# A change to a kernel

A Trainium2 kernel in raw Bass. Each change is traced through the code before it is run; then its result is given, and at the end why.

## The inputs

From the reference program:

~~~python
D_MODEL = 2048
BATCH = 1
SEQ = 256
DEPTH = 1
MIX_WIDTH = D_MODEL
POOL_WIDTH = MIX_WIDTH // 2
RWKV_WIDTH = MIX_WIDTH - POOL_WIDTH
POOL_WINDOWS = (2, 4, 8, 16)
N_POOL_GROUPS = len(POOL_WINDOWS)
POOL_GROUP = POOL_WIDTH // N_POOL_GROUPS
HEAD_SIZE = 64
N_RWKV_HEADS = RWKV_WIDTH // HEAD_SIZE
D_DECAY_LORA = 64
D_AAA_LORA = 64
D_MV_LORA = 32
D_GATE_LORA = 160
D_FF = 4 * D_MODEL
D_PLE = 256
NORM_EPS = 1e-6
GN_EPS = 64e-5
SHIFT_WIDTH = 3 * RWKV_WIDTH + D_DECAY_LORA + D_AAA_LORA + D_GATE_LORA
IN_WIDTH = POOL_WIDTH + SHIFT_WIDTH
GLA_HEADS = 4
GLA_DK = D_MODEL // 16
GLA_DV = D_MODEL // 8
GLA_GATE_RANK = 16
GLA_GATE_TAU = 16.0
GLA_CHUNK = 64
CONV_WIDTH = 4
NSA_HEADS = 8
NSA_KV_HEADS = 2
NSA_GROUP = NSA_HEADS // NSA_KV_HEADS
NSA_HEAD_DIM = 128
CMP_BLOCK = 32
CMP_STRIDE = 16
CMP_HIDDEN = 128
SEL_BLOCK = 64
SEL_TOPK = 16
WINDOW = 512
Q_BLOCK = 128
D_FF_2 = -(-8 * D_MODEL // (3 * 256)) * 256
EPS = 1e-6
NEG = -1e30
GLA_QK = GLA_HEADS * GLA_DK
def setup_inputs(seed=0):
    out = dict(first_inputs(seed))
    for name, value in second_inputs(seed + 1).items():
        if name != "x":
            out[name + "_2"] = value
    return out
def setup_inputs(seed=0):
    import zlib
    import numpy as np
    out = dict(_drawn_inputs(seed))
    spreads = {}
    factors = {'attn_norm': 3.089,
     'k_k': 6.054,
     'gn_g': 6.863,
     'gn_b': 6.575,
     'mlp_norm': 2.685,
     'ple_norm': 174.383,
     'attn_norm_g_2': 4.241,
     'gla_gate_w2_2': 3.24,
     'gla_gate_b_2': 64.0,
     'gla_norm_g_2': 6.719,
     'nsa_q_norm_g_2': 8.0,
     'nsa_kc_norm_g_2': 200.0,
     'nsa_ks_norm_g_2': 26.646,
     'nsa_kw_norm_g_2': 23.585,
     'cmp_k_pos_2': 8.0,
     'cmp_v_pos_2': 22.983,
     'ffn_norm_g_2': 12.669}
    for name, (base, spread) in spreads.items():
        noise = np.random.default_rng([zlib.crc32(name.encode()), seed]).standard_normal(out[name].shape)
        drawn = base * np.exp(spread * noise) if base else spread * noise
        out[name] = __import__('jax').numpy.asarray(drawn.astype(out[name].dtype))
    for name, factor in factors.items():
        out[name] = (out[name] * factor).astype(out[name].dtype)
    return out
~~~

## The kernel

This version passes the check below. Parts that the changes do not touch are left out, as marked.

~~~python
from contextlib import ExitStack
import numpy as np
import concourse.bass as bass
from concourse import mybir
F32 = mybir.dt.float32
ALU = mybir.AluOpType
ACT = mybir.ActivationFunctionType
AX = mybir.AxisListType.X
P = 128
T = 256
TT = T // P
D = 2048
KT = D // P
# ... lines 14 to 18 left out
HM = RW // P
C = 64
NCH = T // C
KAPPA = float(np.exp(-0.5))
GN_EPS = 64e-5
LEVELS = (2, 4, 8, 16, 32)
# ... lines 25 to 32 left out
def constants():
# ... lines 34 to 40 left out
    c["levels"] = np.concatenate([((q // b) % 2 == 1) & (j // b == q // b - 1) for b in LEVELS], 1)
    c["level1"] = (j % 2 == 1) & (q == j - 1)
    c["eye64"] = q == j
# ... lines 44 to 59 left out
    parts, at = constants(), 0
# ... lines 61 to 65 left out
         ("mu_shift", 26), ("mu_tail", 1), ("pool_scale", 8), ("w0", 8)],
        [("a0", 8), ("k_k", 8), ("k_a", 8), ("r_k", 8), ("gla_conv_w_2", 64), ("gla_gate_b_2", 4),
         ("gla_norm_g_2", 2), ("nsa_q_norm_g_2", 1), ("nsa_kc_norm_g_2", 1), ("nsa_ks_norm_g_2", 1),
         ("nsa_kw_norm_g_2", 1), ("gn_g", 8), ("gn_b", 8)]]
COL = {}
for _t, _rows in enumerate(ROWS):
    _at = P * _t
    for _n, _r in _rows:
        COL[_n] = _at
        _at += _r
    assert _at <= P * (_t + 1)
# ... lines 77 to 84 stand in the diff
    go_ready gs_ready gqk_ready gk_turned gv_ready pos_loaded xc_ready on_ready on_turned nsq_ready k_sums
    hid_ready cmp_ready nk_ready on_read sc_read sc_ready kc_squared cs_read cs_ready att_out pt_copied
    prob_ready pt_ready pt_used gla_low ffn2_silu ffn2_mul ffn2_low act_step norm_mean norm_root
    w_high x0_loaded x1_loaded n1_dve n1_act x1_high in_high wag_shifted lc_ready sd_ready gn_var gn_root
    pool_out mixed_high mixed conv_done la_soft gd_ready gexp_ready level_diff level_exp gout_ready
    k_var k_root gla_high max_ready exp_done att_high dve_step x_high bonus_done ffn1_high fing_loaded
    wag_loaded0 wag_loaded1 glamask_loaded ffn2_high pool_step w_loaded0 w_loaded1 w_loaded2 w_loaded3
    chunk_summed chunk_scaled rs_ready rb_turned ffn2_scaled lr_ready
"""
def build(nc, inp, consts, out):
# ... lines 95 to 98 left out
        at = nc.sbuf_base - 4 * int(np.prod(shape[1:]))
# ... lines 100 to 105 left out
        if ap.tensor.name == "arena":
# ... lines 107 to 129 left out
    arena = sbuf("arena", [P, NA], *R32_AT)
    PS = ctx.enter_context(nc.psum_tensor("PS", [P, 8, 512], F32))
    S = {n: ctx.enter_context(nc.semaphore(n)) for n in SIGNALS.split()}
    def con(name):
        at, n = CONST_AT[name]
# ... lines 135 to 153 left out
    ident, tri, eye64 = con("ident"), con("tri"), con("eye64")
    pair = [PS[:, 0:2, :], PS[:, 2:4, :]]
    def half(g):
        return pair[g].rearrange("p b (f t) -> p (b f) t", f=2)
    def out_rows(g):
        return pair[g].rearrange("p b (h t) -> p h b t", h=2)
    def by_half(a):
        return a.rearrange("p (h b) t -> p h b t", h=2)
    def unit_at(s, j):
        return ring[:, s, 2048 * j:2048 * (j + 1)]
    def half_at(s, q):
        return ring[:, s, 1024 * q:1024 * (q + 1)]
    def slot(s):
# ... lines 167 to 172 stand in the diff
    Z = area(0, 27, ZW)
    zr, zk, zv = (Z[:, 8 * i:8 * i + 8, 1:ZW] for i in range(3))
    B = 27 * ZW
    tmp1, tmp2, lw, ga, kk = (area(B + 2048 * i, HM, T) for i in range(5))
    AR_AT = B + 5 * 2048
    AR = area(AR_AT, HM, NCH, P)
    BK = area(AR_AT + 4096, HM, NCH, P)
    SD_AT = AR_AT + 8192
    PEND = area(SD_AT + 512, HM, NCH)
    ZSB = area(SD_AT + 544, HM, C)
    prow = area(AR_AT + 5120, 2, P)
    wag = area(AR_AT, KT, 288)
    G = area(B, HM, 2, NCH, P)
    DTi = area(AR_AT + 4096, HM, NCH, C)
    Di = area(AR_AT + 6144, HM, NCH, C)
    Fi = area(B + 4 * 2048, HM, NCH, C)
# ... lines 189 to 203 left out
    INV = (2, 3, 0, 1)
# ... lines 205 to 235 left out
    def high_home(n, i, j):
# ... lines 237 to 240 left out
        elif n >= N_F2:
# ... lines 242 to 244 left out
        elif N_GLA <= n < N_KCVC:
            return area(GLAW_AT + 2080 * j + GLA, 2048)
        elif N_GATE <= n < N_GLA:
# ... lines 248 to 263 left out
    WD = [area(1024 + 1024 * i, GH, T) for i in range(2)]
# ... lines 265 to 268 left out
    CV = area(GC + 4096, 16, T)
# ... lines 270 to 287 left out
    GDEC = small[:, 8:8 + GH * NCH].rearrange("p (h c) -> p h c", h=GH)
# ... lines 289 to 341 left out
    def _(sp):
# ... lines 343 to 348 left out
        def k_halves(n, name, c0, nc=CW, k0=0, nk=KT // 2, i=None, per=2, step=0, k_step=0):
            w = W[name].rearrange("(k p) n -> p k n", p=P)
            dsts, srcs = [], []
            for h in range(2):
                m = nk if isinstance(nk, int) else nk[h]
                first = nk if isinstance(nk, int) else nk[0]
                ks = slice(k0 + h * first, k0 + h * first + m) if i is None or not k_step else \
                    slice(i * k_step + k0 + h * first, i * k_step + k0 + h * first + m)
                cs = slice(c0, c0 + nc) if i is None or not step else slice(i * step + c0, i * step + c0 + nc)
# ... lines 358 to 360 left out
        def column_halves(n, name, c0, i=None, per=2, step=0):
            w = W[name].rearrange("(k p) n -> p k n", p=P)
            dsts, srcs = [], []
            for h in range(2):
                at = c0 + h * CW // 2
                dsts.append(ring[:, n % 2, 4096 * h:4096 * (h + 1)].rearrange("p (k n) -> p k n", k=KT))
                srcs.append(w[:, :, slice(at, at + CW // 2) if i is None else slice(i * step + at, i * step + at + CW // 2)])
# ... lines 368 to 379 left out
        for t, rows in enumerate(ROWS):
            at = 0
            for name, n in rows:
# ... lines 383 to 385 left out
                elif name == "mu_tail":
                    dst, src = prow[at:at + 1, t, 0:32], W["mu_shift"][26 * P:].unsqueeze(0)
                elif name == "r_k":
                    src = W["r_k"].rearrange("(r e) c -> r (e c)", e=2)
                elif name == "gla_conv_w_2":
# ... lines 391 to 421 left out
        sp.wait_ge(S["s_ready"], NCH - 1)
# ... lines 423 to 460 left out
    def _(pe):
# ... lines 462 to 473 left out
        def three(dst, weights, tokens, first, last, early=False):
            (wh, wl), (xh, xl) = weights, tokens
            for q, (w, x) in enumerate(((wh, xh), (wh, xl), (wl, xh))):
                mm = pe.matmul(dst, r32(w, early), r32(x, early), start=first and q == 0, stop=last and q == 2)
            return mm
        def split_rows(n, g, tokens, i=None, per=2, fresh=None):
            xh, xl = tokens
            for j in range(4):
# ... lines 482 to 486 left out
                for f in range(2):
                    for k in range(8):
                        if fresh and j == 1 and f == 0 and k in (4, 6):
                            pe.wait_ge(S["x_low"], XSPLIT[fresh] + 5 + k // 2)
                        c = slice(f * P, (f + 1) * P)
# ... lines 492 to 509 left out
        def split_tokens(n, out, xh, xl, i=None, per=2, units=UNITS[4], ready=None, after=None):
            for q, j in enumerate(units):
# ... lines 512 to 515 left out
                for k in range(4):
                    for t in range(TT):
                        x, tok = 4 * q + k, slice(t * P, (t + 1) * P)
# ... lines 519 to 559 left out
        def split_kr(n):
            pe.wait_ge(S["z_copied"], n)
            for j in range(4):
# ... lines 563 to 568 left out
                for f in range(2):
                    for k in range(8):
                        c = slice(f * P, (f + 1) * P)
# ... lines 572 to 574 left out
        def heads(lhs, rhs):
            for m in range(HM):
                mm = pe.matmul(PS[:, 4 + m // 2, m % 2 * T:(m % 2 + 1) * T], lhs(m), rhs(m), start=True, stop=True)
# ... lines 578 to 591 left out
        pe.wait_ge(S["rkr_ready"], 1)
# ... lines 593 to 595 left out
        pe.wait_ge(S["bk_ready"], 1)
        pe.wait_ge(S["head_acts"], 5)
        for g in range(2 * (NCH - 1)):
            c, m0 = g // 2, g % 2 * 4
            if g >= 4:
                pe.wait_ge(S["bk_copied"], g - 3)
            for m in range(4):
                mm = pe.transpose(PS[:, 4 + g % 4, m * P:(m + 1) * P], BK[:, m0 + m, c, :], ident)
            mm.then_inc(S["bk_turned"], 1)
        pe.wait_ge(S["ar_ready"], 1)
        pe.wait_ge(S["z_copied"], 7)
        def chunk_scores(m):
            if m == 1:
                pe.wait_ge(S["z_copied"], 8)
            if m >= 2:
                pe.wait_ge(S["score_masked"], 2 * m - 2)
            for c in range(NCH):
                for e in range(2):
                    mm = pe.matmul(PS[:, (2 * m + e + 2) % 4, c * P:(c + 1) * P], BK[HALF[e], m, c, :], AR[HALF[e], m, c, :],
                                   start=True, stop=True)
                    if c == NCH - 1:
                        mm.then_inc(S["score_ready"], 1)
        def pool_tile(q, half):
            u = 24 + q
            if half == 0:
                pe.wait_ge(S["in_low"], u + 1)
                if q < 2:
                    pe.wait_ge(S["bk_copied"], 2 * (NCH - 1))
                elif q != 5:
# ... lines 625 to 631 left out
        def pool_half(x):
            pool_tile(2 + x // 2, x % 2)
        for m in range(HM):
            chunk_scores(m)
            if m % 2:
                pool_tile(m // 4, m // 2 % 2)
        def inverse_group(g, bank, lhs, rhs):
            for m in range(2 * g, 2 * g + 2):
                for c in range(NCH):
                    for e in range(2):
                        h = HALF[e]
# ... lines 643 to 684 stand in the diff
            return PS[HALF[c % 2], 4 + 2 * (c // 2) + e, m * C:(m + 1) * C]
        def state_part(c):
            for m in range(HM):
                for e in range(2):
                    pe.matmul(y_out(c, e, m), AR[HALF[e], m, c, C:P], SD[c % 2][HALF[e], m, :], start=(m == 0), stop=False)
        def chunk_part(c):
            for m in range(HM):
                for e in range(2):
                    mm = pe.matmul(y_out(c, e, m), G[:, m, e, c, C:P], UV(c)[:, m, e, :], start=False, stop=(m == HM - 1))
            mm.then_inc(S["y_ready"], 1)
        for c in range(NCH):
            pe.wait_ge(S["s_placed0"], c + 1)
            pe.wait_ge(S["s_placed1"], c + 1)
            if c == 2:
                pe.wait_ge(S["v_placed"], c + 1)
            for m in range(HM):
                for e in range(2):
                    mm = pe.matmul(PS[HALF[e], 0, m * C:(m + 1) * C], G[:, m, e, c, 0:C], UV(c)[:, m, e, :],
                                   start=True, stop=True)
            mm.then_inc(S["zc_ready"], 1)
            if 0 < c < NCH - 1:
                chunk_part(c - 1)
            if c == 2:
                pe.wait_ge(S["v_placed"], NCH)
            state_part(c)
            pe.wait_ge(S["zc_copied"], c + 1)
            for m in range(HM):
                for e in range(2):
                    mm = pe.matmul(PS[HALF[e], 1, m * C:(m + 1) * C], DTi[HALF[e], m, c, :], ZSB[HALF[e], m, :],
                                   start=True, stop=True)
            mm.then_inc(S["u_ready"], 1)
            if c < 3:
                pool_half(6 + 2 * c)
            pe.wait_ge(S["u_placed0"], c + 1)
            pe.wait_ge(S["u_placed1"], c + 1)
            if c < NCH - 1:
# ... lines 721 to 725 left out
                pool_half(7 + 2 * c)
                if c < 2:
                    if c == 0:
                        pe.wait_ge(S["z_copied"], 13)
                    turn_v(c + 2)
                else:
                    chunk_part(c)
        chunk_part(NCH - 1)
# ... lines 734 to 814 left out
        def half_unit(n, q):
# ... lines 816 to 819 left out
            for f in range(2):
                c = slice(f * P, (f + 1) * P)
                for k in range(4):
                    dst, x = pair[g][:, f, h * T:(h + 1) * T], (XH[:, k0 + k, :], actT[:, k0 + k, :])
                    first, last = k0 + k == 0, k0 + k == KT - 1
                    if n in (N_KSVS, N_KWVW) and h == 1:
                        mm = three(dst, (x[0][:, c], x[1][:, c]), (wh[:, k, :], wl[:, k, :]), first, last)
                    else:
                        mm = three(dst, (wh[:, k, c], wl[:, k, c]), x, first, last)
# ... lines 829 to 847 left out
        def gla_scores(n):
            lhs, rhs = (CV[:, 4:8, :], CV[:, 0:4, :]) if n == 0 else (WD[(n - 1) % 2],) * 2
# ... lines 850 to 857 left out
            for c in range(NCH):
                for h in range(GH):
                    at = (h * TT + c // 2) * C
                    mm = pe.matmul(PS[HALF[c % 2], 4 + n % 4, at:at + C], lhs[:, h, c * C:(c + 1) * C],
# ... lines 862 to 877 left out
        def scan_step(c):
# ... lines 879 to 894 left out
            if c < NCH - 1:
# ... lines 896 to 971 left out
        scan_step(NCH - 1)
# ... lines 973 to 975 left out
        pe.wait_ge(S["gs_step"], GH * (NCH - 1))
# ... lines 977 to 983 left out
        def first_half(*qs):
            for q in qs:
# ... lines 986 to 994 left out
                for k in range(2):
                    for t in range(TT):
                        x, tok = 2 * (q % 4) + k, slice(t * P, (t + 1) * P)
# ... lines 998 to 1058 left out
        for c in range(4):
# ... lines 1060 to 1062 left out
            for j in (2 * (c % 2), 2 * (c % 2) + 1):
                pe.wait_ge(S["w_low"], split_count(n, j))
                wh, wl = (a.rearrange("p (k n) -> p k n", k=4) for a in (high_home(n, i, j), unit_at(n % 2, j)))
                for k in range(4):
                    for t in range(TT):
                        x, tok = 8 + j % 2 * 4 + k, slice(t * P, (t + 1) * P)
# ... lines 1069 to 1101 left out
    def _(act):
# ... lines 1103 to 1107 left out
        def copy(dst, src, scale=1.0):
            return act.activation(dst, src, ACT.Copy, scale=scale)
# ... lines 1110 to 1124 left out
        def tokens_high(p, gain, c):
            banks = 2 if p == "n4" else 4
            for j in (2 * c, 2 * c + 1):
                act.wait_ge(S["norm_turned"], KT // 2 * NORMS[p] + j + 1)
                for q in range(2):
                    k = 2 * j + q
                    by = gain4[:, k:k + 1] if p == "n4" else col(gain, k)
                    ins = copy(r32(TOK[p][0][:, k, :]), PS[:, 8 - banks + j % banks, q * T:(q + 1) * T], by)
# ... lines 1133 to 1136 left out
        def high(n, js, i=None, per=2, units=UNITS[4], free=False):
            for j in js:
# ... lines 1139 to 1143 left out
                copy(r32(high_home(n, i, j)), unit_at(n % 2, j)).then_inc(S["w_high"], counts(units, j))
# ... lines 1145 to 1147 left out
        for j in range(1, KT // 2, 2):
            act.wait_ge(S["norm_turned"], j + 1)
            for q in range(2):
                k = 2 * j + q
                ins = copy(actT[:, k, :], PS[:, j, q * T:(q + 1) * T], gain1[:, k:k + 1])
# ... lines 1153 to 1155 left out
        for h in range(2):
            act.wait_ge(S["n1_dve"], 6 + h)
            copy(r32(XH1[h]), XN1[:, h, :].rearrange("p (k t) -> p k t", k=8)).then_inc(S["x1_high"], 1)
        def high1(n, *js):
            for j in js:
# ... lines 1161 to 1164 left out
                copy(r32(high_at(u), True), unit_at(1, j)).then_inc(S["in_high"], 1)
        high1(1, 0, 1)
        act.wait_ge(S["side_turned"], 2)
        copy(pcol[:], PS[:, 5, 0:2 * P]).then_inc(S["z_copied"], 1)
# ... lines 1169 to 1176 left out
        def z_out(n):
            act.wait_ge(S["w_used"], used(n))
            at = (8, 12, 0, 4, 16, 20)[n - N_KRV]
            for i in range(4):
                z, mu = pair[n % 2][:, i % 2, i // 2 * T:(i // 2 + 1) * T], col("mu_shift", at + i)
                copy(Z[:, at + i, 1:ZW], z, omu[:, at + i:at + i + 1])
                ins = copy((VM if at < 16 else tmp1)[:, (at + i) % 8, :], z, mu)
# ... lines 1184 to 1194 left out
        act.wait_ge(S["shifted"], 1)
        for m in range(HM):
            copy(kk[:, m, :], zk[:, m, :], col("k_k", m))
# ... lines 1198 to 1220 left out
        act.wait_ge(S["ar_ready"], 1)
        copy(kk.rearrange("p m t -> p (m t)"), banks4).then_inc(S["head_acts"], 1)
        high1(6, 3)
        high1(7, 0)
        for g in range(2 * (NCH - 1)):
            c, m0 = g // 2, g % 2 * 4
            act.wait_ge(S["bk_turned"], g + 1)
            copy(BKtok(c)[:, m0:m0 + 4, :], PS[:, 4 + g % 4, :].rearrange("p (m j) -> p m j", m=4)).then_inc(S["bk_copied"], 1)
        def pool_in(q):
            act.wait_ge(S["w_used"], used(N_POOL + q // 4, unit=q % 4 + 1))
            copy(ZP[:, q, 16:PW], PS[:, pool_bank(q), 0:T]).then_inc(S["z_copied"], 1)
        z_out(6)
        high1(7, 1)
# ... lines 1234 to 1242 stand in the diff
                h = HALF[1 - e]
                ins = copy(UV(c)[h, :, e, :], PS[h, 4 + c, :].rearrange("p (m i) -> p m i", m=HM))
            ins.then_inc(S["v_placed"], 1)
        high1(7, 3)
# ... lines 1247 to 1253 stand in the diff
        place_v(1)
        pool_in(4)
        high1(8, 2)
        def group_root(t):
            act.wait_ge(S["gn_var"], t + 1)
            act.activation(gns, gnv, ACT.Sqrt).then_inc(S["gn_root"], 1)
        def mixer_high(q):
            copy(r32(XH[:, 4 * q:4 * q + 4, :]), actT[:, 4 * q:4 * q + 4, :]).then_inc(S["mixed_high"], 1)
        def pool_scaled(h):
            act.wait_ge(S["w_used"], used(N_SMALL, unit=1 + 3 * h))
            for m in range(4 * h, 4 * h + 4):
                copy(actT[:, m, :], PS[:, m // 2, m % 2 * T:(m % 2 + 1) * T], col("pool_scale", m)).then_inc(S["pool_out"], 1)
            act.wait_ge(S["pool_out"], 4 * h + 4)
            mixer_high(h)
        def gate_out(h):
            act.wait_ge(S["w_used"], used(N_SMALL, unit=2 + h))
            copy(GT[:, 4 * h:4 * h + 4, :].rearrange("p m t -> p (m t)"), banks4[:, 1024 * h:1024 * (h + 1)])\
                .then_inc(S["gate_copied"], 1)
        for c in range(NCH):
            act.wait_ge(S["u_ready"], c + 1)
            copy(UV(c)[LO, :, 0, :], PS[LO, 1, :].rearrange("p (m i) -> p m i", m=HM)).then_inc(S["u_placed0"], 1)
            if c < 3:
                pool_in(5 + c)
            if c < NCH - 1:
                act.wait_ge(S["sd_ready"], c + 1)
                copy(UV(c + 1)[LO, :, 0, :], SD[(c + 1) % 2][LO]).then_inc(S["s_placed0"], 1)
# ... lines 1280 to 1283 left out
            elif c == 2:
                group_root(0)
            if c % 2:
                t = c // 2
                act.wait_ge(S["y_ready"], c + 1)
                copy(Ytok[:, t, :].rearrange("p (m e i) -> p e m i", m=HM, e=2),
# ... lines 1290 to 1306 left out
        for i in range(F1_PARTS):
            for c in range(8):
# ... lines 1309 to 1313 left out
                if i == F1_PARTS - 1:
                    if c == 0:
                        act.wait_ge(S["side_turned"], 3)
                        copy(pT.rearrange("p k t -> p (k t)"), PS[:, 4, :]).then_inc(S["side_copied"], 1)
# ... lines 1318 to 1338 left out
        def high_half(n, *qs):
            for q in qs:
# ... lines 1341 to 1344 left out
                elif q % 2:
# ... lines 1346 to 1348 left out
                copy(r32(HIH[q % 4]), half_at(n % 2, q)).then_inc(S["w_high"], 1)
# ... lines 1350 to 1362 left out
        def values_out(n):
            act.wait_ge(S["groups_read"], 10 + n - N_KSVS)
            for t in range(TT):
                ins = copy(VSW[:, n - N_KSVS, t], pair[n % 2][:, t, T:2 * T], rs_n4[:, t:t + 1])
# ... lines 1367 to 1376 left out
        copy(r32(SWH), SW).then_inc(S["w_high"], 1)
# ... lines 1378 to 1399 left out
        lbc = LB.rearrange("p h (c j) -> p h c j", c=NCH)
# ... lines 1401 to 1418 left out
        def v_copy(t):
            act.wait_ge(S["gv_turned"], t + 1)
            copy(VTOK[:, t, :], PS[:, 4 + 2 * t:6 + 2 * t, :].rearrange("p b n -> p (b n)")).then_inc(S["gkv_copied"], 1)
        def o_copy(t):
            act.wait_ge(S["go_ready"], 2 * t + 2)
            copy(OT[:, t, :], PS[:, 4:6, :].rearrange("p b n -> p (b n)")).then_inc(S["o_copied"], 1)
        act.wait_ge(S["gk_turned"], 1)
        copy(KTOK.rearrange("p t h d -> p (t h d)"), PS[:, 6:8, :].rearrange("p b n -> p (b n)")).then_inc(S["gkv_copied"], 1)
# ... lines 1427 to 1431 left out
        for i in range(2):
            copy(XC[i][:, :, 30:31], PS[:, 2, i * CB:(i + 1) * CB].unsqueeze(2)).then_inc(S["side_copied"], 1)
# ... lines 1434 to 1438 left out
        def high_first(*qs):
            for q in qs:
# ... lines 1441 to 1445 left out
                elif q < 4:
                    act.wait_ge(S["on_read"], 4)
                elif q % 2:
# ... lines 1449 to 1451 left out
                copy(r32(HIO[q % 4]), half_at(n % 2, q % 8)).then_inc(S["w_high"], 1)
# ... lines 1453 to 1459 left out
        def attention_high(t, kv):
            k = 8 + kv * GRP
            copy(r32(XH2[:, k:k + GRP, t * P:(t + 1) * P]), PS[:, kv, :].rearrange("p (h t) -> p h t", h=GRP))\
# ... lines 1463 to 1469 left out
        for i in range(4):
            act.wait_ge(S["on_read"], i + 1)
            copy(r32(XH2[:, 2 * i:2 * i + 2, :]), actT[:, 2 * i:2 * i + 2, :]).then_inc(S["gla_high"], 1)
        act.wait_ge(S["w_used"], used(N_CMP))
        for i in range(2):
            link(copy(HB[i][:, 0:1], PS[:, 3, i * 31 + 30:i * 31 + 31]))
# ... lines 1476 to 1481 left out
        copy(VCMP.rearrange("p v d -> p (v d)"), PS[0:NB, 3, P:P + KVH * DH]).then_inc(S["side_copied"], 1)
# ... lines 1483 to 1499 left out
        for kv in range(KVH):
            for s, kt in [(s, kt) for s in range(2) for kt in range(TT)] + [(2, 0)]:
                act.wait_ge(S["pt_ready"], g + 1)
                act.wait_ge(S["pt_used"], g - 3)
                if s == 2:
                    ins = copy(PTC[g % 4], PS[0:NB, PT_BANKS[g % 4], :])
                else:
                    ins = copy(PTR[g % 4], PS[:, PT_BANKS[g % 4], :])
# ... lines 1508 to 1516 left out
        for c in range(4):
# ... lines 1518 to 1521 left out
            elif c == 2:
                high(N_F2, (0, 1))
        high(N_F2, (2,))
        def ffn2_part(n0, groups, i=None, last=False):
            plan = [UNITS[4]] * (2 * groups) + [UNITS[groups]] * 4 + [UNITS[4]]
            for c, (units, after) in enumerate(zip(plan, plan[1:])):
# ... lines 1528 to 1532 left out
                if not (last and c == len(plan) - 2):
# ... lines 1534 to 1539 left out
        ffn2_part(N_F2 + F2_PARTS * F2_N, F2_LAST, last=True)
    @block.vector
    def _(v):
# ... lines 1543 to 1551 left out
        def rms(p, to):
            v.wait_ge(S["chunk_summed"], SUMMED[p])
            link(v.tensor_reduce(ss, chunk_sums, AX, ALU.add))
            return root(p, v.tensor_scalar(ms, ss, 1.0 / D, EPS, ALU.mult, ALU.add), to)
# ... lines 1556 to 1558 left out
        def copy_rows(n, rows=RB):
            v.wait_ge(S["rb_turned"], n)
            link(v.tensor_copy(rows, PS[:, 4, 0:T]))
        def times_rows(dst, src, rows=RB):
            by = rows[0:dst.shape[0]]
# ... lines 1564 to 1582 left out
        def add_out(w, g, at, by=None):
            v.wait_ge(S["w_used"], w)
            if by is None:
                ins = v.tensor_tensor(xs[:, :, at], pair[g], xs[:, :, at], ALU.add)
            else:
                for t in range(TT):
                    ins = v.scalar_tensor_tensor(xs[:, t, at], pair[g][:, t], by[:, t:t + 1], xs[:, t, at], ALU.mult, ALU.add)
            ins.then_inc(S["sum_step"], 1)
        def columns(c):
            return slice(CW * c, CW * (c + 1))
# ... lines 1593 to 1601 left out
        link(v.tensor_tensor_reduce(out=XN1[:, 1, :], in0=xs[:, 1, :], in1=xs[:, 1, :], scale=1.0, scalar=0.0,
                                    op0=ALU.mult, op1=ALU.add, accum_out=ss[:, 1:2]))
        v.wait_ge(S["chunk_summed"], SUMMED["n1"])
        link(root("n1", v.tensor_scalar(ms, ss, 1.0 / D, EPS, ALU.mult, ALU.add), rs))
# ... lines 1606 to 1611 left out
        def low1(n, *js):
            for j in js:
                u = 4 * (n - N_KRV) + j
                v.wait_ge(S["in_high"], u + 1)
                w = unit_at(1, j)
                v.tensor_tensor(r32(w), w, high_of(high_at(u), True), ALU.subtract).then_inc(S["in_low"], 1)
# ... lines 1618 to 1621 left out
        low1(1, 0, 1)
# ... lines 1623 to 1626 left out
        v.tensor_scalar(omu, pcol[:, mu:mu + 24], -1.0, 1.0, ALU.mult, ALU.add)
# ... lines 1628 to 1632 left out
        for q, n in ((0, P), (1, P), (2, 32)):
            z = Z[0:n, 24 + q, 1:ZW]
            ins = v.scalar_tensor_tensor(z, DIF[0:n, q, :], pcol[0:n, mu + 24 + q:mu + 25 + q], z, ALU.mult, ALU.add)
        ins.then_inc(S["wag_shifted"], 1)
        v.wait_ge(S["wag_shifted"], 1)
        def shift(q, moved, m0=0, n=HM):
            z = Z[:, 8 * q + m0:8 * q + m0 + n, 2:ZW]
            return v.tensor_tensor(z, z, moved[:, m0:m0 + n, 0:T - 1], ALU.add)
        low1(1, 2, 3)
        low1(2, 0, 1, 2, 3)
        low1(3, 0, 1)
        v.wait_ge(S["z_copied"], 4)
        shift(1, VM).then_inc(S["shifted"], 1)
        low1(3, 2, 3)
        v.wait_ge(S["head_acts"], 1)
        for m in range(HM):
            ins = v.tensor_tensor_scan(lw[:, m, :], con("keep"), lw[:, m, :], 0.0, ALU.mult, ALU.add)
        ins.then_inc(S["lc_ready"], 1)
        low1(4, 0, 1, 2)
# ... lines 1652 to 1656 left out
        low1(4, 3)
        reciprocals(2, 2)
        low1(5, 0)
        reciprocals(4, 2)
        low1(5, 1)
# ... lines 1662 to 1664 left out
        lwc, kkc = (a.rearrange("p m (c j) -> p (m c) j", c=NCH) for a in (lw, kk))
# ... lines 1666 to 1669 left out
        low1(5, 2)
# ... lines 1671 to 1676 left out
        low1(5, 3)
        link(v.scalar_tensor_tensor(zk, tmp1, 1.0, zk, ALU.add, ALU.mult))
        for m in range(HM):
            ins = v.scalar_tensor_tensor(tmp1[:, m, :], zr[:, m, :], col("r_k", m), zk[:, m, :], ALU.mult, ALU.mult)
        ins.then_inc(S["rkr_ready"], 1)
        low1(6, 0)
        v.tensor_tensor(ga, kk, ga, ALU.mult)
        v.wait_ge(S["rkr_ready"], 1)
        def chunks(a):
            return a.rearrange("p m (c j) -> p m c j", c=NCH)
        v.tensor_tensor(AR[:, :, :, C:P], chunks(zr), chunks(lw), ALU.mult).then_inc(S["ar_ready"], 1)
        low1(6, 1)
        v.wait_ge(S["ar_ready"], 1)
        for e in range(2):
            h = HALF[e]
            v.tensor_tensor(BK[h, :, :, e * C:(e + 1) * C], chunks(ga)[h], chunks(tmp2)[h], ALU.mult)
            ins = v.tensor_tensor(BK[h, :, :, (1 - e) * C:(2 - e) * C], chunks(zk)[h], chunks(tmp2)[h], ALU.mult)
            if e == 0:
                low1(6, 2)
        ins.then_inc(S["bk_ready"], 1)
        low1(6, 3)
# ... lines 1698 to 1703 stand in the diff
                v.wait_ge(S["shifted"], 2 + g // 2)
# ... lines 1705 to 1710 stand in the diff
                v.wait_ge(S["score_masked"], g + 1)
                ins = v.tensor_tensor(DTi[:, m], DTi[:, m], over(eye64, NCH), ALU.add)
                if m % 2:
                    ins.then_inc(S["dt_ready"], 1)
            if g == 1:
# ... lines 1716 to 1743 stand in the diff
        gsq = area(8 * ZW, 16, C)
        def group_squares(t):
            v.wait_ge(S["y_copied"], t + 1)
            y = Ytok[:, t, :].rearrange("p (h i) -> p h i", h=16)
            link(v.tensor_reduce(gnm, y, AX, ALU.add))
            link(v.tensor_scalar(gnm, gnm, 1.0 / C, None, ALU.mult))
            link(v.tensor_tensor(y, y, along(gnm, C), ALU.subtract))
            link(v.tensor_tensor(gsq, y, y, ALU.mult))
        def group_variance():
            link(v.tensor_reduce(gnv, gsq, AX, ALU.add))
            v.tensor_scalar(gnv, gnv, 1.0 / C, GN_EPS, ALU.mult, ALU.add).then_inc(S["gn_var"], 1)
# ... lines 1755 to 1759 left out
        for c in range(NCH):
# ... lines 1761 to 1764 left out
            if c < 2:
                low1(8, 2 + c)
            elif c == 2:
                group_squares(0)
            if c < NCH - 1:
                v.wait_ge(S["s_ready"], c + 1)
                now, then = SD[c % 2], SD[(c + 1) % 2]
                link(v.tensor_tensor(then, PS[:, 2, :].rearrange("p (m i) -> p m i", m=HM), now, ALU.add))
                v.tensor_tensor(then, then, along(PEND[:, :, c], C), ALU.mult).then_inc(S["sd_ready"], 1)
                v.wait_ge(S["sd_ready"], c + 1)
                v.tensor_copy(UV(c + 1)[HI, :, 1, :], then[HI]).then_inc(S["s_placed1"], 1)
# ... lines 1776 to 1789 left out
        for t in range(TT):
            v.wait_ge(S["yn_turned"], t + 1)
            tok = slice(t * P, (t + 1) * P)
            for m in range(HM):
                ins = v.scalar_tensor_tensor(actT[:, 8 + m, tok], PS[:, 4 + 2 * t + m // 4, m % 4 * P:(m % 4 + 1) * P],
                                             col("gn_g", m), bonus[:, m, tok], ALU.mult, ALU.add)
        link(ins)
        v.wait_ge(S["gate_copied"], 2)
        for h in range(2):
            x = slice(8 + 4 * h, 12 + 4 * h)
# ... lines 1800 to 1803 left out
        for c in range(4):
# ... lines 1805 to 1808 left out
            add_out(used(N_OUT + c), c % 2, columns(c))
        for i in range(F1_PARTS):
            for c in range(8):
# ... lines 1812 to 1824 left out
                if 1 <= c <= 4:
                    v.wait_ge(S["ffn1_high"], i * 4 + c)
                    tiles = slice(4 * (c - 1), 4 * c)
                    v.tensor_tensor(r32(actT[:, tiles]), RQ[(c - 1) % 2], high_of(XD[:, tiles]), ALU.subtract).then_inc(S["ffn1_low"], 1)
                low(n + 1, (0, 1, 2), i, 8)
                if c >= 4:
                    add_out(used(n, i, 8), c % 2, columns(c - 4), rs_sq)
        def scale_residual(c):
# ... lines 1833 to 1835 left out
            r = xs[:, :, columns(c)]
            v.tensor_tensor(r, r, over(fing[:, c], TT), ALU.mult).then_inc(S["chunk_scaled"], 1)
        for c in range(4):
            n, r = N_GATE + c, xs[:, :, columns(c)]
# ... lines 1840 to 1849 left out
            v.tensor_tensor(r, r, gate_sb, ALU.add).then_inc(S["sum_step"], 1)
# ... lines 1851 to 1855 left out
        def conv(m0):
            for w in range(4):
                for m in range(m0, m0 + 4):
# ... lines 1859 to 1861 left out
                    else:
                        ins = v.scalar_tensor_tensor(CV[:, m, :], x, tap, CV[:, m, :], ALU.mult, ALU.add)
# ... lines 1864 to 1872 left out
        for c in range(4):
            n = N_GLA + c
            low(n, (3,))
            if c == 0:
# ... lines 1877 to 1881 left out
                link(v.tensor_reduce(scaled_ss, scaled_sums, AX, ALU.add))
                for _ in range(2):
                    link(v.tensor_tensor(scaled_ss, scaled_ss, rs_fin, ALU.mult))
                link(root("scaled", v.tensor_scalar(ms, scaled_ss, 1.0 / D, EPS, ALU.mult, ALU.add), rs_n4))
# ... lines 1886 to 1891 left out
            elif c < 3:
# ... lines 1893 to 1923 left out
        def add_scores(*levels):
            for n in levels:
# ... lines 1926 to 1929 left out
                v.tensor_tensor(tmp if n else sc, bank8(4 + n % 4), mask, ALU.mult).then_inc(S["gsc_masked"], 1)
                v.wait_ge(S["gsc_masked"], n + 1)
                if n:
                    v.tensor_tensor(sc, sc, tmp, ALU.add).then_inc(S["gsc_summed"], 1)
# ... lines 1934 to 1940 left out
        def states(c):
            v.wait_ge(S["go_ready"], c + 1)
            v.wait_ge(S["gs_ready"], c + 1)
            for h in range(GH):
# ... lines 1945 to 1947 left out
                else:
                    v.scalar_tensor_tensor(GS[:, h, :], GS[:, h, :], GDEC[:, h, c:c + 1], src, ALU.mult, ALU.add)\
# ... lines 1950 to 1967 left out
        for h in range(GH):
            ins = v.tensor_scalar(LB[:, h, :], PS[:, 6 + h // 2, h % 2 * T:(h % 2 + 1) * T], col("gla_gate_b_2", h), None, ALU.add)
# ... lines 1970 to 1973 left out
        for h in range(GH):
            ins = v.tensor_tensor_scan(LB[:, h, :], con("keep"), LB[:, h, :], 0.0, ALU.mult, ALU.add)
        link(ins)
        lbf = LB.rearrange("p h (c j) -> p (h c) j", c=NCH)
        v.tensor_tensor(K4.rearrange("p h (c j) -> p (h c) j", c=NCH), along(lbf[:, :, C - 1], C), lbf, ALU.subtract)\
# ... lines 1979 to 2011 left out
        for i in range(2):
            ins = v.tensor_scalar(RK[:, i], PS[:, 4 + i, :], 1.0 / DH, EPS, ALU.mult, ALU.add)
        ins.then_inc(S["k_var"], 1)
        v.wait_ge(S["k_sums"], 2)
        v.tensor_scalar(QRS.rearrange("p t h -> p (t h)"), PS[:, 6, 0:TT * NH], 1.0 / DH, EPS, ALU.mult, ALU.add)\
# ... lines 2017 to 2046 left out
        def add_first(c):
            v.wait_ge(S["w_used"], 4 * N_OUT2 + 2 * c + 2)
            for t in range(TT):
                r = xs[:, t, columns(c)]
                ins = v.scalar_tensor_tensor(r, r, rs_fin[:, t:t + 1], first_sums[c][:, t], ALU.mult, ALU.add)
            ins.then_inc(S["sum_step"], 1)
        def o_norm(t):
# ... lines 2054 to 2056 left out
            link(v.tensor_reduce(om, oj, AX, ALU.add))
            v.tensor_scalar(ov, om, 1.0 / GDV, EPS, ALU.mult, ALU.add).then_inc(S["gn_var"], 1)
# ... lines 2059 to 2061 left out
        def scores_out(t, s):
            nk = (t + 1) * P
            for h in range(NH):
                u = (t * 2 + s) * NH + h
                v.wait_ge(S["sc_ready"], u + 1)
                v.scalar_tensor_tensor(PSW[t][:, s, h, :], PS[:, u % 3, 0:nk], QRS[:, t, h:h + 1],
                                       con("causal")[:, 2 * P - nk:2 * P] if t else con("causal")[:, P:2 * P],
                                       ALU.mult, ALU.add).then_inc(S["sc_read"], 1)
        def block_scores_out(t):
# ... lines 2071 to 2074 left out
            link(v.tensor_tensor(PCM[:, t], PCM[:, t], over(con("cmpbias")[:, t * NB:(t + 1) * NB], NH), ALU.add))
# ... lines 2076 to 2114 left out
        def mixed_low(i):
            v.wait_ge(S["gla_high"], i + 1)
            x = slice(2 * i, 2 * i + 2)
# ... lines 2118 to 2138 left out
        v.tensor_scalar(KCSQ, PS[:, 3, 480:480 + 2 * NB], 1.0 / DH, EPS, ALU.mult, ALU.add).then_inc(S["k_var"], 1)
# ... lines 2140 to 2175 left out
        for c in range(4):
# ... lines 2177 to 2180 left out
            elif c == 2:
                low(N_F2, (0, 1))
            add_out(4 * N_REST2 + 2 * c + 2, c % 2, columns(c))
        low(N_F2, (2,))
        def ffn2_part(n0, groups, muls, i=None, last=False):
# ... lines 2186 to 2188 left out
            for c, (units, after) in enumerate(zip(plan, plan[1:])):
# ... lines 2190 to 2195 left out
                if c % 2 == 0 and 2 <= c <= 2 * groups:
                    m = c // 2 - 1
                    v.wait_ge(S["ffn2_high"], at(muls + m + 1))
                    tiles = slice(4 * m, 4 * m + 4)
                    v.tensor_tensor(r32(actT[:, tiles]), RQ[1], high_of(HD[:, tiles]), ALU.subtract).then_inc(S["ffn2_low"], 1)
                if not (last and c == len(plan) - 2):
# ... lines 2202 to 2207 left out
                elif c < 2 * groups:
# ... lines 2209 to 2211 left out
                elif c >= 2 * groups:
                    g = c - 2 * groups
                    add_out(used(n, i, F2_N), g % 2, columns(g), rs_n5)
        for i in range(F2_PARTS):
            ffn2_part(N_F2, F2_GROUPS, 0, i)
        ffn2_part(N_F2 + F2_PARTS * F2_N, F2_LAST, F2_PARTS * F2_GROUPS, last=True)
    @block.gpsimd
    def _(pool):
# ... lines 2220 to 2231 left out
        pool.wait_ge(S["shifted"], 3)
# ... lines 2233 to 2236 left out
        for m in range(HM):
            ins = pool.tensor_scalar(bonus[:, m, :], bonus[:, m, :], col("gn_b", m), None, ALU.add)
        ins.then_inc(S["bonus_done"], 1)
        for m in range(HM):
# ... lines 2241 to 2243 left out
            for k in range(g + 1):
                dst = PB[k % 2]
                link(pool.tensor_tensor(dst[:, 16:PW], src[:, 16:PW], src[:, 16 - 2 ** k:PW - 2 ** k], ALU.add))
# ... lines 2247 to 2323 left out
~~~

## The check

Each version is built for the chip and then run in the instruction-level simulator with its race detector on. The run must end, and the outputs must be finite and agree with the reference within bounds. A version can fail by a data race, a semaphore race, a deadlock, NaN or inf, wrong values, a read of memory that it has not written, or a refusal by the build. The simulator fills memory that was never written with NaN and refuses most reads of bytes that still belong to an earlier tile.

## Change 1, to the kernel above

~~~diff
--- before.py
+++ after.py
@@ -77,8 +77,8 @@
 SIGNALS = """
     w_used const_loaded zeroed rows_loaded norm_turned waup_loaded gup_loaded y_ready x_loaded sum_step
     out_stored w_low x_low rms_placed side_turned z_copied x1_low in_low head_sums wa_ready kk_squared head_acts
-    rkr_ready bk_ready bk_copied bk_turned ar_ready score_masked score_ready dt_ready d_turned d_ready d_added
-    dt_added f_ready f_masked df_ready dft_ready shifted v_turned v_placed at_placed s_placed0 s_placed1
+    rkr_ready bk_ready bk_copied bk_turned ar_ready score_masked score_ready dt_ready d_ready d_added
+    dt_turned f_ready f_masked df_ready corner_ready corner_placed shifted v_turned v_placed at_placed s_placed0 s_placed1
     zc_ready zc_copied u_ready u_placed0 u_placed1 s_ready pool_ready y_copied gate_copied yn_ready yn_turned
     ffn1_relu ffn1_low ptok_loaded side_copied pproj_loaded proj_ready groups_read half_used sw_loaded low_rank
     gw2_loaded silu_qk lb_in level_ready gsc_masked gsc_ready gv_turned gkv_copied gsc_summed gs_step o_copied
@@ -167,6 +167,9 @@
         return ring[:, s, :].rearrange("p (k n) -> p k n", k=KT)
     LO, HI = slice(0, C), slice(C, P)
     HALF = [LO, HI]
+    B32 = C // 2
+    EARLIER = [slice(C * e, C * e + B32) for e in range(2)]
+    LATE = [slice(C * e + B32, C * e + C) for e in range(2)]
     ss, ms, sq, rs = (small[:, 2 * i:2 * i + 2] for i in range(4))
     gnm, gnv, gns = (small[:, 8 + 16 * i:24 + 16 * i] for i in range(3))
     ZW = T + 1
@@ -643,42 +646,52 @@
                         at = (m % 2 * NCH + c) * C
                         mm = pe.matmul(PS[h, bank, at:at + C], lhs(h, m, c, e), rhs(h, m, c, e), start=True, stop=True)
             return mm
-        for g in range(4):
-            pe.wait_ge(S["dt_ready"], g + 1)
-            pe.wait_ge(S["score_masked"], 2 * HM - 3 + g)
-            inverse_group(g, INV[g], lambda h, m, c, e: DTi[h, m, c, :], lambda h, m, c, e: eye64[h]).then_inc(S["d_turned"], 1)
         def turn_v(c):
             for m in range(HM):
                 for e in range(2):
                     mm = pe.matmul(PS[HALF[1 - e], 4 + c, m * C:(m + 1) * C], zv[HALF[e], m, c * C:(c + 1) * C],
                                    eye64[HALF[e]], start=True, stop=True)
             mm.then_inc(S["v_turned"], 1)
-        for lv in range(len(LEVELS)):
-            last = lv == len(LEVELS) - 1
-            pool_half(lv)
+        def corner_group(g, bank, rows, lhs, rhs):
+            for m in range(4 * g, 4 * g + 4):
+                for c in range(NCH):
+                    for e in range(2):
+                        at = (m % 4 * NCH + c) * B32
+                        mm = pe.matmul(PS[rows[e], bank, at:at + B32], lhs(m, c, e), rhs(m, c, e), start=True, stop=True)
+            return mm
+        pool_half(0)
+        for lv in range(len(LEVELS) - 1):
             for g in range(4):
                 if lv == 0:
+                    pe.wait_ge(S["score_masked"], 2 * HM - 3 + g)
                     pe.wait_ge(S["d_ready"], g + 1)
                 else:
                     pe.wait_ge(S["d_added"], 4 * (lv - 1) + g + 1)
-                    pe.wait_ge(S["dt_added"], 4 * (lv - 1) + g + 1)
                 inverse_group(g, INV[g], lambda h, m, c, e: G[h, m, e, c, 0:C], lambda h, m, c, e: Di[h, m, c, :])\
                     .then_inc(S["f_ready"], 1)
-            if last:
-                pe.wait_ge(S["shifted"], 3)
-                for c in range(2):
-                    turn_v(c)
+            pool_half(1 + lv)
             for g in range(4):
                 pe.wait_ge(S["f_masked"], 4 * lv + g + 1)
-                if not last:
-                    if g >= 2:
-                        pe.wait_ge(S["d_added"], 4 * lv + g - 1)
-                    inverse_group(g, 4 + g % 2, lambda h, m, c, e: DTi[h, m, c, :], lambda h, m, c, e: Fi[h, m, c, :])\
-                        .then_inc(S["df_ready"], 1)
-                inverse_group(g, INV[g], lambda h, m, c, e: Fi[h, m, c, :], lambda h, m, c, e: DTi[h, m, c, :])\
-                    .then_inc(S["dft_ready"], 1)
+                if lv:
+                    pe.wait_ge(S["dt_turned"], 4 * (lv - 1) + g + 1)
+                if g >= 2:
+                    pe.wait_ge(S["d_added"], 4 * lv + g - 1)
+                inverse_group(g, 4 + g % 2, lambda h, m, c, e: DTi[h, m, c, :], lambda h, m, c, e: Fi[h, m, c, :])\
+                    .then_inc(S["df_ready"], 1)
+        for g in range(2):
+            pe.wait_ge(S["d_added"], 4 * (len(LEVELS) - 2) + 2 * g + 2)
+            corner_group(g, INV[g], LATE, lambda m, c, e: G[EARLIER[e], m, e, c, B32:C],
+                         lambda m, c, e: Di[EARLIER[e], m, c, 0:B32]).then_inc(S["f_ready"], 1)
+        pe.wait_ge(S["shifted"], 3)
+        for c in range(2):
+            turn_v(c)
+        for g in range(2):
+            pe.wait_ge(S["dt_turned"], 4 * (len(LEVELS) - 2) + 2 * g + 2)
+            pe.wait_ge(S["f_masked"], 4 * (len(LEVELS) - 1) + 2 * g + 2)
+            corner_group(g, INV[2 + g], EARLIER, lambda m, c, e: Fi[LATE[e], m, c, 0:B32],
+                         lambda m, c, e: DTi[LATE[e], m, c, B32:C]).then_inc(S["corner_ready"], 1)
         pool_half(len(LEVELS))
-        pe.wait_ge(S["dt_added"], 4 * len(LEVELS))
+        pe.wait_ge(S["corner_placed"], 4)
         pe.wait_ge(S["v_placed"], 2)
         pe.wait_ge(S["at_placed"], 2)
         def y_out(c, e, m):
@@ -1234,9 +1247,6 @@
         pool_in(0)
         high1(7, 2)
         pool_in(1)
-        for g in range(4):
-            act.wait_ge(S["d_turned"], g + 1)
-            copy(Di[:, 2 * g:2 * g + 2].rearrange("p m c j -> p (m c j)"), PS[:, INV[g], :]).then_inc(S["d_ready"], 1)
         def place_v(c):
             act.wait_ge(S["v_turned"], c + 1)
             for e in range(2):
@@ -1247,7 +1257,7 @@
         for q in range(2, 4):
             pool_in(q)
             high1(8, q - 2)
-        act.wait_ge(S["f_ready"], 4 * len(LEVELS))
+        act.wait_ge(S["f_ready"], 4 * (len(LEVELS) - 1) + 2)
         for e in range(2):
             copy(G[HALF[e], :, e, :, 0:C], AR[HALF[e], :, :, 0:C]).then_inc(S["at_placed"], 1)
         place_v(0)
@@ -1698,6 +1708,12 @@
         v.wait_ge(S["z_copied"], 7)
         shift(2, tmp1, 0, 4).then_inc(S["shifted"], 1)
         low1(7, 0)
+        def block_turn(g):
+            return v.transpose(Di[:, 2 * g:2 * g + 2].rearrange("p m c j -> p (m c j)"),
+                               DTi[:, 2 * g:2 * g + 2].rearrange("p m c j -> p (m c j)"))
+        def block_turn_back(g):
+            return v.transpose(DTi[:, 2 * g:2 * g + 2].rearrange("p m c j -> p (m c j)"),
+                               Di[:, 2 * g:2 * g + 2].rearrange("p m c j -> p (m c j)"))
         for g in range(2 * HM):
             m, e = g // 2, g % 2
             if g in (0, 2):
@@ -1705,6 +1721,9 @@
             v.wait_ge(S["score_ready"], g + 1)
             scores = PS[:, (g + 2) % 4, :].rearrange("p (c j) -> p c j", c=NCH)
             v.tensor_tensor(G[:, m, e], scores, over(tri, NCH), ALU.mult)
+            if g >= 4 and g % 4 == 0:
+                v.wait_ge(S["dt_ready"], g // 4)
+                block_turn(g // 4 - 1).then_inc(S["d_ready"], 1)
             v.tensor_tensor(DTi[HALF[e], m], scores[HALF[e], :, 0:C], over(con("level1")[HALF[e]], NCH), ALU.mult)\
                 .then_inc(S["score_masked"], 1)
             if e:
@@ -1716,28 +1735,50 @@
                 v.wait_ge(S["z_copied"], 8)
                 shift(2, tmp1, 4, 4).then_inc(S["shifted"], 1)
                 low1(7, 1)
+        v.wait_ge(S["dt_ready"], 4)
+        block_turn(3).then_inc(S["d_ready"], 1)
         low1(7, 2)
-        v.wait_ge(S["dt_ready"], 4)
         def eight(a, g):
             return a[:, 2 * g:2 * g + 2].rearrange("p m c j -> p (m c) j")
         def bank8(b):
             return PS[:, b, :].rearrange("p (q j) -> p q j", q=8)
+        def block_added(lv, g):
+            v.wait_ge(S["df_ready"], 4 * lv + g + 1)
+            v.tensor_tensor(eight(Di, g), bank8(4 + g % 2), eight(Di, g), ALU.add).then_inc(S["d_added"], 1)
+        def block_turned(lv, g):
+            v.wait_ge(S["d_added"], 4 * lv + g + 1)
+            block_turn_back(g).then_inc(S["dt_turned"], 1)
+        def corners(a, g, rows, columns):
+            return a[rows, 4 * g:4 * g + 4, :, columns].rearrange("p m c j -> p (m c) j")
+        def bank16(b, rows):
+            return PS[rows, b, :].rearrange("p (q j) -> p q j", q=16)
         v.wait_ge(S["bonus_done"], 1)
-        for lv in range(len(LEVELS)):
+        for lv in range(len(LEVELS) - 1):
             mask = con("levels")[:, lv * C:(lv + 1) * C]
             for g in range(4):
                 v.wait_ge(S["f_ready"], 4 * lv + g + 1)
                 v.tensor_tensor(eight(Fi, g), bank8(INV[g]), over(mask, 8), ALU.mult).then_inc(S["f_masked"], 1)
-            for g in range(4):
-                if lv < len(LEVELS) - 1:
-                    v.wait_ge(S["df_ready"], 4 * lv + g + 1)
-                    v.tensor_tensor(eight(Di, g), bank8(4 + g % 2), eight(Di, g), ALU.add).then_inc(S["d_added"], 1)
-                v.wait_ge(S["dft_ready"], 4 * lv + g + 1)
-                v.tensor_tensor(eight(DTi, g), bank8(INV[g]), eight(DTi, g), ALU.add).then_inc(S["dt_added"], 1)
             if lv == 0:
                 low1(7, 3)
-            elif lv in (1, 3):
-                low1(8, lv // 2)
+            elif lv in (1, 2):
+                low1(8, lv - 1)
+            block_added(lv, 0)
+            block_added(lv, 1)
+            block_turned(lv, 0)
+            block_added(lv, 2)
+            block_turned(lv, 1)
+            block_added(lv, 3)
+            block_turned(lv, 2)
+            block_turned(lv, 3)
+        for g in range(2):
+            v.wait_ge(S["f_ready"], 4 * (len(LEVELS) - 1) + g + 1)
+            for e in range(2):
+                v.tensor_copy(corners(Fi, g, LATE[e], slice(0, B32)), bank16(INV[g], LATE[e])).then_inc(S["f_masked"], 1)
+        for g in range(2):
+            v.wait_ge(S["corner_ready"], g + 1)
+            for e in range(2):
+                v.tensor_copy(corners(DTi, g, EARLIER[e], slice(B32, C)), bank16(INV[2 + g], EARLIER[e]))\
+                    .then_inc(S["corner_placed"], 1)
         v.memset(SD[0], 0.0)
         for e in range(2):
             v.memset(UV(0)[HALF[e], :, e, :], 0.0).then_inc(S[f"s_placed{e}"], 1)
~~~

### Trace

1. Hunks in order.
 - SIGNALS: `d_turned`, `dt_added`, `dft_ready` go; `dt_turned`, `corner_ready`, `corner_placed` come.
 - Slices: `B32` = 32, `EARLIER` = 0:32 and 64:96, `LATE` = 32:64 and 96:128.
 - Tensor queue: the matmul transposes of `DTi` go. Four levels run instead of five, without the second product into `DTi`. New `corner_group` works on banks `INV[0..1]` = 2, 3 and `INV[2..3]` = 0, 1.
 - Scalar queue: the copies PSUM to `Di` go, with their `d_turned` waits; the `f_ready` wait becomes 18.
 - Vector queue: `block_turn` (`DTi` to `Di`) is called inside the score loop at g = 4, 8, 12 and once after it. `block_turn_back`, `block_added` and the corner copies replace the level tail.

2. Is a Vector transpose of a 128 x 512 operand the right transpose? The Trainium skill's VectorE page says this engine transposes independent 32x32 blocks, not a full matrix. `level1` keeps q = j - 1 with j odd, so no entry crosses row 32. Levels 2, 4, 8 and 16 stay inside 32x32 diagonal blocks, and the off-diagonal blocks hold zeros. A per-block transpose therefore equals the 64x64 transpose for these levels. Both operands are SBUF and start at the same partition.

3. Corner algebra. With D = [[A,0],[X,B]], the first product is `G[EARLIER[e], m, e, c, B32:C]` transposed times `Di[EARLIER[e], m, c, 0:B32]`, giving 32 rows on `LATE[e]`. The level-32 mask is all ones on that block, so a plain copy suffices. The second takes `Fi[LATE[e], m, c, 0:B32]` and `DTi[LATE[e], m, c, B32:C]`, giving the transposed corner on `EARLIER[e]`, which is where `DTi` needs it. Starts 0, 32, 64 and 96 are legal tile positions. The column `(m % 4 * NCH + c) * B32` reaches 15*32 + 32 = 512, one bank, and `bank16` reads the same order. The maths holds.

4. Counts. `f_ready` reaches 16 after four levels and 18 after the corners, matching the Scalar wait. `f_masked` reaches 16 + 4; the waits are 18 and 20. `dt_turned` reaches 16; the corner waits are 14 and 16. `d_added` reaches 16; the corner waits are 14 and 16. `corner_placed` reaches 4, as awaited. `d_ready` reaches 4, as awaited at level 0. No cycle appears: at level 0 `df` g=2 needs `d_added` 1, which of the `df` groups needs only `df_ready` 1.

5. PSUM reuse. Does `df` group 2 overwrite bank 4 before it is read? `pe.wait_ge(S["d_added"], 4 * lv + g - 1)` is 1 for g = 2, so group 0 was read. `f` of the next level into `INV[g]` waits `d_added` of that group, issued after its `f_masked` read. `turn_v` on banks 4 and 5 follows the corner wait for `d_added` 16. Closed.

6. Moved writer of `Di`. Before, `Di` was written by the Scalar copies after `d_turned`, whose matmuls sat on the Tensor queue behind every `chunk_scores`. Now `Di` is written inside the score loop. What else lives there? `BK = area(AR_AT + 4096, HM, NCH, P)` covers 8*4*128 = 4096 words, AR_AT+4096 to AR_AT+8192, with 512 words per m. `DTi` takes AR_AT+4096 to +6144, and `Di = area(AR_AT + 6144, HM, NCH, C)` takes +6144 to +8192. So `Di[:, 2k:2k+2]`, 512 words at AR_AT+6144+512k, is exactly `BK[:, 4+k]`.

7. `DTi` in the loop: is that overlay protected? `DTi[HALF[e], m]` lies in `BK[HALF[e], m//2]`, and the Vector queue has waited `score_ready` g+1, so that half of BK m was read. Safe, which also confirms that the overlay is real.

8. `block_turn(0)` at g = 4. The waits are `score_ready` >= 5 (m=2, e=0 done) and `dt_ready` >= 1. It writes `BK[:, 4]` on all partitions. `chunk_scores(4)` reads `BK[HALF[e], 4, c, :]`, after `pe.wait_ge(S["score_masked"], 2 * m - 2)` = 6. The sixth increment comes from g = 5, later on the Vector queue than the turn. So the keys of heads m=4 are replaced by `Di` before they are read, on every schedule. That access is ordered, but its values are wrong and finite.

9. `block_turn(1)` at g = 8 writes `BK[:, 5]`. The Vector side waits `score_ready` >= 9, met by chunk 4, e=0, and `dt_ready` >= 2, from g = 7. `chunk_scores(5)` waits `score_masked` >= 8, the increment of g = 7, which is before the turn. Tensor runs chunk 4, e=1 and then chunk 5 with no wait on anything after g = 7. Vector waits for nothing from chunk 5. Write and read of `BK[:, 5]` are thus unordered: a data race between VectorE and TensorE.

10. `block_turn(2)` at g = 12 writes `BK[:, 6]` with `score_ready` >= 13, that is, chunk 6, e=0 finished. The e=1 matmul reading `BK[HI, 6]` may still be running, for `score_ready` 14 is not awaited until g = 13. This is a second unordered pair. `block_turn(3)` comes after `score_ready` 16 and is safe for `BK[:, 7]`.

11. Remaining places. `block_turned(lv, g)` writes `DTi` after `df_ready` of that group, and the next `df` waits `dt_turned`. `at_placed` overwrites `G` only after `f_ready` 18, past the last corner read of `G`. The pool bank lines are left out.

12. Weighing: the early `Di` writes hit live `BK`. The g = 4 one corrupts scores with an ordered access, which shows only as wrong outputs at the end. The g = 8 and g = 12 ones are unordered against TensorE reads, which the race detector should report during the run. The forecast is a data race, with wrong values as the runner-up.

Verdict before the run: it fails with a data race (chance of passing: 4 in 100).

### Result

The version failed with a data race.

~~~text
RaceCondition: Single-core race (core 0)
WRITE(arena) without proper synchronization with prior op READ(arena) which is PE instruction #1382, but this WRITE is only synchronized with PE instructions through #1380.
Prior Instruction I-2009 :  PE Matmult wait:S[score_masked]>=8 out=[dt.float32@PS_set:[[4096, 128], [1, 128]]] in=[dt.float32@arena_set+19739:[[26560, 64], [1, 128]], dt.float32@arena_set+23835:[[26560, 64], [1, 128]]] start_tensor_calc=True stop_tensor_calc=True tile_size=(64, 128) tile_position=(0, 0) 
Current Instruction I-19936 : DVE StreamTranspose wait:S[dt_ready]>=2 out=[dt.float32@arena_set+23835:[[26560, 128], [1, 512]]] in=[dt.float32@arena_set+21787:[[26560, 128], [1, 512]]]  update:S[d_ready]++1
~~~

## Trying a fix

Step 9 found it: the matmul with `score_masked` >= 8 reads `BK[:, 5]` at arena+23835, where the transpose with `dt_ready` >= 2, `block_turn(1)`, writes. Steps 8 and 10 are the same slip. Turn k needs both halves of chunk 4 + k read: `score_ready` >= 10 + 2k.

~~~diff
--- before.py
+++ after.py
@@ -1722,7 +1722,7 @@
             scores = PS[:, (g + 2) % 4, :].rearrange("p (c j) -> p c j", c=NCH)
             v.tensor_tensor(G[:, m, e], scores, over(tri, NCH), ALU.mult)
-            if g >= 4 and g % 4 == 0:
-                v.wait_ge(S["dt_ready"], g // 4)
-                block_turn(g // 4 - 1).then_inc(S["d_ready"], 1)
+            if g >= 10 and g % 2 == 0:
+                v.wait_ge(S["dt_ready"], g // 2 - 4)
+                block_turn(g // 2 - 5).then_inc(S["d_ready"], 1)
             v.tensor_tensor(DTi[HALF[e], m], scores[HALF[e], :, 0:C], over(con("level1")[HALF[e]], NCH), ALU.mult)\
                 .then_inc(S["score_masked"], 1)
~~~

Turns 0, 1 and 2 now run at g = 10, 12 and 14, behind `score_ready` 11, 13 and 15, where 10, 12 and 14 are needed. The `dt_ready` waits stay 1, 2 and 3, and `d_ready` still reaches 4 in group order. Tensor awaits `d_ready` only after all scores, so no cycle appears. The remaining risk is a hidden fault in left-out overlays, such as `UV` or the `high1` homes, now that the Scalar waits are gone. Chance of passing: 72 in 100.

The patched version failed with a data race.

~~~text
RaceCondition: Single-core race (core 0)
WRITE(arena) without proper synchronization with prior op READ(arena) which is DVE instruction #193, but this WRITE is only synchronized with DVE instructions through #192.
Prior Instruction I-20073 : DVE StreamTranspose wait:S[d_added]>=15 out=[dt.float32@arena_set+22299:[[26560, 128], [1, 512]]] in=[dt.float32@arena_set+24347:[[26560, 128], [1, 512]]]  update:S[dt_turned]++1
Current Instruction I-18258 : ACT Activation wait:S[v_turned]>=2 out=[dt.float32@arena_set+1724187:[[26560, 64], [128, 8], [1, 64]]] in=[dt.float32@PS_set+264704:[[4096, 64], [1, 512]], 0, 1, 0] func=ActivationFunctionType.Copy 
~~~

### A second try, on top of the first

The first fault is gone and a second, hidden one shows. The prior read at arena+24347 is `block_turned(3, 2)`, with `d_added` >= 15, reading `Di` group 2. The current write is the copy in `place_v(1)`, with `v_turned` >= 2: 1724187 = 64 * 26560 + 24347, so `UV(1)` on the upper half starts in that group. `turn_v` follows `d_added` 16 and the first corner products, but no wait for `dt_turned` 16. Vector adds group 3 before `block_turned(3, 2)` and `block_turned(3, 3)`, so both reads can come after `v_turned` 2. The change made Vector the last reader of `Di` but left Scalar waiting only for Tensor's `f_ready`. A repair can supply `dt_turned` 16 before the placement; beside the `f_ready` wait it covers `place_v(0)` too, and leaves Tensor's order alone.

~~~diff
--- before.py
+++ after.py
@@ -1259,4 +1259,5 @@
             high1(8, q - 2)
         act.wait_ge(S["f_ready"], 4 * (len(LEVELS) - 1) + 2)
+        act.wait_ge(S["dt_turned"], 4 * (len(LEVELS) - 1))
         for e in range(2):
             copy(G[HALF[e], :, e, :, 0:C], AR[HALF[e], :, :, 0:C]).then_inc(S["at_placed"], 1)
~~~

`dt_turned` ends at 4 * 4 = 16, after every Vector read of `Di`, so both placements follow them. No cycle appears: Vector reaches 16 with the units that Scalar makes before this wait, and Tensor's second corner product awaits 16 already. The run got past all four levels without another report. What remains is the corner values, which were only traced, and overlays of later stages in left-out lines. Chance of passing: 85 in 100.

The patched version passed the check.

The run confirms the moved turns and the added wait together; the patched version was not run on a chip. The patch cures both races. Try 2's `dt_turned` wait also holds back the `G` copies, which do not touch `Di`, so their overlap with the last turns is given up.

Three readings in the second try are too strong. Vector is not always "the last reader": Tensor's corner products read `Di` too. Scalar was not left waiting "only" for `f_ready`: `place_v` also awaits `v_turned`. The second message does not show that the run "got past all four levels", for it does not show `block_turned(3, 3)` reached.

## Why change 1 failed

Two rules decide the case. A view laid over another may be written only where the write is ordered after the last read of the overwritten words through the old view, which between queues takes a wait that implies that read. When a queue gains a read of a buffer, whatever later overwrites the buffer must be ordered after that read as well, and not only after other queues' reads.

The overlays come from the code for `BK` and `Di`, and from the second message for `UV` and `Di`. The Trainium skill's big-picture page calls unsynchronised access to the same memory by two engines a real hazard, so on a chip the reads could return wrong data too.

Before the change, the Scalar copies wrote `Di` after `d_turned`, whose matmuls followed every `chunk_scores` on the Tensor queue. `Di` had Tensor readers covered by `f_ready` 20, and Vector's own additions were followed by no transpose out of `Di`.

The trace in hindsight. Step 9 decided the first fault, on the overlay computed in step 6. Its pair is the one that the first message reports.

Step 11 looked at the writes of `DTi` and `G`, but not at the Scalar queue's `place_v`, and so missed the second fault. The Scalar wait of 18 in step 4 matches as a count, yet it does not cover the last two `block_turn_back` reads. The home of `UV` is left out, so the printed lines alone did not show this overlap; the second run did.

Step 8's ordered overwrite of `BK[:, 4]` and step 10's unordered pair on `BK[:, 6]` follow from the printed lines, but no message shows either. The patched version has neither: those turns move to g = 10 and g = 14, after chunks 4 and 6. Step 11 left the pool bank lines open as left out; the patched version passes with them as they are.

To carry over. When a write into an overlaid buffer moves earlier, or a queue gains a new read of one, convert all views to word ranges and find the last read of the overwritten words through the old view on each queue. Then check that the semaphore values awaited before each write are raised only after those reads.
